# A change to a kernel

A Trainium2 kernel in raw Bass. Each change is traced through the code before it is run; then its result is given, and at the end why.

## The inputs

From the reference program:

~~~python
D_MODEL = 1024
BATCH = 1
SEQ = 1024
DEPTH = 1
N_META = 16
D_INNER = 2 * D_MODEL
D_ATTN = D_INNER // 4
D_CONV = D_INNER // 4
D_SSM = D_INNER // 2
ATTN_HEADS = 4
ATTN_QK_DIM = D_ATTN // (2 * ATTN_HEADS)
ATTN_V_DIM = 2 * ATTN_QK_DIM
SCONV_WIDTH = 3
SSM_HEAD_DIM = 64
SSM_HEADS = D_SSM // SSM_HEAD_DIM
SSM_GROUPS = 4
SSM_STATE = 128
SSM_CONV_WIDTH = 4
SSM_CONV_DIM = D_SSM + 2 * SSM_GROUPS * SSM_STATE
CHUNK = 128
N_PAD = CHUNK - N_META
NORM_EPS = 1e-5
MASK_VALUE = -1e30
IN_SPLIT_SIZES = (D_ATTN, D_ATTN, D_ATTN, D_ATTN,
                  D_CONV, D_CONV, D_CONV, D_CONV,
                  D_SSM, SSM_CONV_DIM, SSM_HEADS)
N_IN = sum(IN_SPLIT_SIZES)
IN_SPLIT_POINTS = tuple(int(s) for s in np.cumsum(IN_SPLIT_SIZES)[:-1])
kernel_name = "hybrid_diffattn_shortconv_ssd_meta"
_drawn_inputs = setup_inputs
def setup_inputs(seed: int = 0) -> dict:
    key = jax.random.key(seed)
    ks = jax.random.split(key, 16)
    nrm = jax.random.normal
    dt0 = jnp.exp(jax.random.uniform(ks[11], (DEPTH, SSM_HEADS), minval=math.log(1e-3), maxval=math.log(1e-1)))
    return {
        "x": nrm(ks[0], (BATCH, SEQ, D_MODEL), jnp.float32),
        "meta_tokens": nrm(ks[1], (N_META, D_MODEL), jnp.float32),
        "norm_w": 1.0 + 0.02 * nrm(ks[2], (DEPTH, D_MODEL), jnp.float32),
        "w_in": nrm(ks[3], (DEPTH, D_MODEL, N_IN), jnp.float32) * D_MODEL ** -0.5,
        "w_out": nrm(ks[4], (DEPTH, D_INNER, D_MODEL), jnp.float32) * D_INNER ** -0.5,
        "attn_lambda": 0.1 * nrm(ks[5], (DEPTH, 4, ATTN_QK_DIM), jnp.float32),
        "attn_norm_w": 1.0 + 0.02 * nrm(ks[6], (DEPTH, ATTN_V_DIM), jnp.float32),
        "sconv_w": nrm(ks[7], (DEPTH, SCONV_WIDTH, D_CONV), jnp.float32) * SCONV_WIDTH ** -0.5,
        "ssm_conv_w": nrm(ks[8], (DEPTH, SSM_CONV_WIDTH, SSM_CONV_DIM), jnp.float32) * SSM_CONV_WIDTH ** -0.5,
        "ssm_conv_b": 0.02 * nrm(ks[9], (DEPTH, SSM_CONV_DIM), jnp.float32),
        "ssm_a_log": jnp.log(jax.random.uniform(ks[10], (DEPTH, SSM_HEADS), minval=1.0, maxval=16.0)),
        "ssm_dt_bias": dt0 + jnp.log(-jnp.expm1(-dt0)),
        "ssm_d": 1.0 + 0.02 * nrm(ks[12], (DEPTH, SSM_HEADS), jnp.float32),
        "ssm_norm_w": 1.0 + 0.02 * nrm(ks[13], (DEPTH, D_SSM), jnp.float32),
        "final_norm_w": 1.0 + 0.02 * nrm(ks[14], (D_MODEL,), jnp.float32),
    }
def setup_inputs(seed=0):
    import zlib
    import numpy as np
    out = dict(_drawn_inputs(seed))
    spreads = {}
    factors = {'norm_w': 2.699,
     'attn_lambda': 23.9,
     'attn_norm_w': 64.0,
     'ssm_conv_b': 29.152,
     'ssm_d': 64.0,
     'ssm_norm_w': 39.976,
     'final_norm_w': 8.251}
    for name, (base, spread) in spreads.items():
        noise = np.random.default_rng([zlib.crc32(name.encode()), seed]).standard_normal(out[name].shape)
        drawn = base * np.exp(spread * noise) if base else spread * noise
        out[name] = __import__('jax').numpy.asarray(drawn.astype(out[name].dtype))
    for name, factor in factors.items():
        out[name] = (out[name] * factor).astype(out[name].dtype)
    return out
~~~

## The kernel

This version passes the check below. Parts that the changes do not touch are left out, as marked.

~~~python
import math
from contextlib import ExitStack
import numpy as np
import concourse.bass as bass
from concourse import mybir
F32 = mybir.dt.float32
F32R = mybir.dt.float32r
BF16 = mybir.dt.bfloat16
ALU = mybir.AluOpType
ACT = mybir.ActivationFunctionType
AX = mybir.AxisListType
P = 128
D = 1024
T = 1024
META = 16
L = META + T
PIECES = 3
PW = 348
LP = L
KD = D // P
HEADS = 4
QK = 64
QB = T // P
CH = QB + 1
SH = 16
R = SH // HEADS
HD = 64
GW = R * HD
# ... lines 29 to 31 left out
HALF = D // 2
# ... lines 33 to 62 left out
def first_piece(t):
    return FIRST_OF[t]
# ... lines 65 to 70 stand in the diff
    n = 0
    for t in tiles:
        units[n] += [("load", t + 2, d), ("split", t + 1, d)]
        if t == TXS0:
            units[n].append(("params", 0, d))
        for tc in range(len(COLS[t])):
            p = first_piece(t) + tc
            units[n].append(("project", (p, 0), d))
# ... lines 79 to 109 left out
def schedule(last):
    out = []
    def add(name, arg=0, d=0):
        if not (last and d):
            out.append((name, arg, d))
# ... lines 115 to 185 left out
    units[-1].append(("split", TCB, 0))
    units += [[]] * PAUSE
    conv, jobs = half_pieces([TCB, TCC, TCH, TGC], 0)
    jobs = [(n + len(units), job) for n, job in jobs]
# ... lines 190 to 197 stand in the diff
        units += conv
        jobs.pop()
    else:
# ... lines 201 to 206 stand in the diff
            add("chunk", c)
        if 1 <= c - 2 < CH:
# ... lines 209 to 219 stand in the diff
        if c - 1 < CH:
            add("scan", c - 1)
            if 0 < c < CH - 1:
# ... lines 223 to 237 stand in the diff
    add("store_ssm")
    spare(9)
# ... lines 240 to 248 left out
LAST_FILL = (1,) * 9 + (0, 0)
BODY = schedule(False)
# ... lines 251 to 268 stand in the diff
    def begin(self, i):
        if self.before is None:
# ... lines 271 to 282 left out
def build(nc, x, meta_tokens, norm_w, w_in, w_out, attn_lambda, attn_norm_w, sconv_w, ssm_conv_w,
# ... lines 284 to 287 left out
    w_out_rows = w_out.rearrange("a k n -> (a k) n")
    with ExitStack() as ctx:
        def sb(name, shape, dt=F32):
            return ctx.enter_context(nc.sbuf_tensor(name, shape, dt))
        def sem(name):
            return ctx.enter_context(nc.semaphore(name))
# ... lines 294 to 298 left out
        q_hl = sb("q_hl", [P, 4, T], F32R)
# ... lines 300 to 302 left out
        def part(n):
# ... lines 304 to 308 left out
        v_t = part(LP)
# ... lines 310 to 317 left out
        raw = part(3 + LP)
        h_res = work[:, 0:QB * D].rearrange("p (t d) -> p t d", t=QB)
        assert OB == 4 and QB * D <= taken[0] <= 8324
# ... lines 321 to 324 left out
        ring = [[flat[:, at + HALF * m:at + HALF * (m + 1)] for m in range(4)]
                for flat, at in ((k_flat, 0), (q_flat, 0), (q_flat, 4 * HALF), (hi_flat, 0), (lo_flat, 0))]
# ... lines 327 to 333 stand in the diff
        v_blk = conv_b_s[:, 0:QB * P].rearrange("p (n k) -> p n k", n=QB)
        conv_u = sb("conv_u", [P, 2 + LP])
        gate = conv_u[:, 2:2 + LP]
        conv_g = sb("conv_g", [P, LP])
        a_t = conv_g[:, 0:QB * P].rearrange("p (n k) -> p n k", n=QB)
# ... lines 339 to 342 left out
        lm_buf = sb("lm_buf", [P, 3 + LP])
        lmat = lm_buf[:, 0:2 * R * P].rearrange("p (b r n) -> p b r n", b=2, r=R)
        raws = [raw, lm_buf[:, :]]
        xdt = sb("xdt", [P, 2, GW])
        xdd = sb("xdd", [P, 2, GW])
        xd = sb("xd", [P, 2, GW])
# ... lines 349 to 357 left out
        ys = sb("ys", [P, 2, T])
        w_raw_flat = w_raw[:, :, :, :].rearrange("p b k n -> p (b k n)")
# ... lines 360 to 369 stand in the diff
        ident = sb("ident", [P, P])
        ident_b = sb("ident_b", [P, P], BF16)
# ... lines 372 to 376 left out
        rows = conv_g[:, 0:P]
        w_dt = conv_g[:, P:P + KD * SH].rearrange("p (k n) -> p k n", k=KD)
# ... lines 379 to 474 left out
        raw_free = sem("raw_free")
        thc_ok = sem("thc_ok")
        conv_ok = sem("conv_ok")
        v_tr = sem("v_tr")
# ... lines 479 to 498 left out
        convg_ok = sem("convg_ok")
        convg_st = sem("convg_st")
        acum_in = [sem("acum_in0"), sem("acum_in1")]
        seg_ok = sem("seg_ok")
# ... lines 503 to 508 left out
        scan_done = sem("scan_done")
# ... lines 510 to 517 left out
        y_tr = sem("y_tr")
        ys_ok = sem("ys_ok")
# ... lines 520 to 530 stand in the diff
        wo_lo_ok = sem("wo_lo_ok")
        out_k = sem("out_k")
# ... lines 533 to 552 left out
        def y_of(n):
            p, j = n // KS, n % KS
            if n < EARLY:
                return y_early[n]
            if p == M_S2:
                return s2[j]
            if p in (M_S1, M_S3, M_S4):
                return s_tmp[j % 4]
            k_set, half = {M_11: (0, 0), M_12: (1, 0), M_22: (1, 1)}[p]
# ... lines 562 to 570 stand in the diff
            x_tiles = x_rows.rearrange("(t p) d -> p t d", p=P)
            def load_y(k_set, j, half, dst=None):
                k = (SET1, SET2)[k_set][j]
                cols = slice(half * HALF, (half + 1) * HALF)
# ... lines 575 to 596 stand in the diff
                            eng.wait_ge(piece_done, it * PPI + first_piece(a - 2) + 2)
                        else:
# ... lines 599 to 601 left out
                        eng.dma_start(w_raw[:, a % 2, :, :], w_in_t[:, :, bass.ds(it * by + at, P)]).then_inc(w_in_ok[a % 2], 16)
                    elif step == "x_load":
                        n = META if a == 0 else P
                        src = meta_tokens if a == 0 else x_rows[(a - 1) * P:a * P, :]
                        eng.dma_start(x_buf[a][0:n, 0:D], src).then_inc(x_in[a], 16)
# ... lines 607 to 626 left out
                    elif step == "conv" and a == 4:
                        eng.wait_ge(convg_ok, it + 2)
                        eng.dma_start(y_dram[bass.ds(it * P + HEADS * P, P), :], conv_y[:, :]).then_inc(convg_st, 16)
                    elif step == "decay":
                        eng.wait_ge(seg_ok, it * QB + max(a - 2, 0) + 1)
# ... lines 632 to 635 left out
                    elif step == "store_ssm":
                        eng.wait_ge(ys_ok, it * QB + QB + 1)
                        for t in range(2):
                            eng.dma_start(y_dram[bass.ds(it * GW + (2 * HEADS + t) * P, P), :], ys[:, t, :]).then_inc(ssm_st, 16)
                    elif step == "out_load":
                        if a == 0:
                            eng.wait_ge(attn_st, 16 * HEADS + 16)
                            eng.wait_ge(v_tr, HEADS + 1)
                            eng.wait_ge(w_lo_ok, HEADS * NT + 2)
# ... lines 645 to 663 stand in the diff
            def load_x(n, m):
                eng.dma_start(h_res[:, 4 * n:4 * n + 4, m * HALF:(m + 1) * HALF],
                              x_tiles[:, 4 * n:4 * n + 4, m * HALF:(m + 1) * HALF]).then_inc(x_res[n][m], 16)
            load_x(0, 0)
            for j in range(KS):
                if j == 5:
                    eng.wait_ge(convg_st, 16 * HEADS + 16)
                if j == 6:
# ... lines 672 to 706 stand in the diff
                eng.dma_start(out_rows[t * P:(t + 1) * P, :], h_res[:, t, :]).then_inc(out_st, 16)
            eng.wait_ge(out_st, 16 * QB)
        @block.gpsimd
        def _(eng):
# ... lines 711 to 726 left out
            eng.memset(v_meta[:, :], 0.0).then_inc(consts, 1)
# ... lines 728 to 740 stand in the diff
                        eng.tensor_tensor(w_lo[:, a % 2, ks, :], w_raw[:, a % 2, ks, :],
                                          w_hi[:, a % 2, ks, :].bitcast(F32), ALU.subtract).then_inc(w_lo_ok, 1)
# ... lines 743 to 745 left out
                    elif step == "w_dt":
                        eng.wait_ge(wd_hi_ok, 1)
                        eng.tensor_tensor(wd[:, :, SH:2 * SH], w_dt, wd[:, :, 0:SH].bitcast(F32), ALU.subtract).then_inc(wd_lo_ok, 1)
# ... lines 749 to 751 left out
                    elif step == "chunk" and a < CH - 1:
                        n = META if a == 0 else P
                        eng.wait_ge(xdt_ok, it * CH + a + 1)
                        eng.wait_ge(scan_done, it * CH + max(a - 1, 0) + 1)
                        eng.tensor_tensor(xdd[0:n, a % 2, :].rearrange("p (r d) -> p r d", r=R),
                                          xdt[0:n, a % 2, :].rearrange("p (r d) -> p r d", r=R),
# ... lines 758 to 762 left out
                                          sg[:, 4, a, :].unsqueeze(2).to_broadcast([P, R, HD]), ALU.mult).then_inc(sd_ok, 1)
# ... lines 764 to 782 stand in the diff
        @block.scalar
        def _(eng):
            def high_y(n):
                p, j = n // KS, n % KS
                if n >= RING:
                    q, at = (n - RING) // KS, (n - RING) % KS
                    if at < KS - max(JOINT[q], 1):
                        eng.wait_ge(out_k, sum(KS - max(JOINT[r], 1) for r in range(q)) + at + 1)
                    else:
                        eng.wait_ge(out_bank, 4 * q + 4)
                if p == M_11:
                    eng.wait_ge(ya_in[j], 16)
                elif p == M_12:
                    eng.wait_ge(ya_in[j], 32)
                elif p < M_22:
# ... lines 798 to 818 stand in the diff
                        if steps is AHEAD and a == TV:
                            free = FIRST.index(first_piece(TQ) + NQ - 1) + 1
# ... lines 821 to 828 left out
                    elif step == "x_square":
# ... lines 830 to 833 left out
                        eng.activation((th_tile, conv_y)[a % 2][0:n, 0:D], x_buf[a][0:n, 0:D], ACT.Square, accum_out=ss[0:n, a:a + 1]).then_inc(x_sq, 1)
# ... lines 835 to 856 left out
                    elif step == "piece":
# ... lines 858 to 861 left out
                        src = pb[o % 2][:, 0:cb - ca]
                        if t != TCH:
                            eng.wait_ge(piece_done, it * PPI + o + 2)
                        if t == TQ:
                            eng.wait_ge(s_done, it * 2 * QB + 1)
                            to = slice(ca - META, cb - META)
                            eng.mul(q_hi[0][0:QK, to], src[0:QK, :], QK ** -0.5)
                            eng.mul(q_hi[1][QK:P, to], src[QK:P, :], QK ** -0.5).then_inc(qk_hi_ok, 1)
# ... lines 870 to 872 left out
                        elif t == TK:
                            eng.wait_ge(s_done, it * 2 * QB + 1)
                            eng.copy(k_st[0][0:QK, cols], src[0:QK, :])
# ... lines 876 to 881 stand in the diff
                            eng.copy(conv_b_s[:, cols], src).then_inc(bank_free[a % 2], 1)
                        elif t == TCC:
                            eng.wait_ge(convg_ok, it + 1)
                            eng.wait_ge(attn_st, it * 16 + 32)
                            eng.copy(conv_u[:, 2 + ca:2 + cb], src).then_inc(bank_free[a % 2], 1)
                        elif t in (TG, TGC):
                            eng.activation(th_piece[:, a % 2, 0:cb - ca], src, ACT.Tanh, scale=0.5).then_inc(th_ok, 1)
                        elif TXS0 <= t <= TC:
                            eng.wait_ge(raw_free, it * 4 + t - TXS0 + 1)
                            if t == TXS1:
                                eng.wait_ge(scan_done, it * CH + 1)
                            eng.copy(raws[(t - TXS0) % 2][:, 3 + ca:3 + cb], src).then_inc(bank_free[a % 2], 1)
                    elif step == "gate_taps":
                        n = a - TXS0
                        eng.wait_ge(raw_free, it * 4 + n + 3)
                        dst = (xs[:, 0, :], xs[:, 1, :], b_t, c_t)[n]
                        eng.wait_ge(conv_ok, it * 4 + n + 1)
                        eng.activation(th_tile[:, :], dst, ACT.Tanh, scale=0.5).then_inc(thc_ok, 1)
# ... lines 900 to 923 left out
                    elif step == "decay":
                        eng.wait_ge(seg_ok, it * QB + a + 1)
# ... lines 926 to 930 left out
                    elif step == "norm":
# ... lines 932 to 934 left out
                        eng.activation(th_tile[:, 0:GW], y_n[:, a % 2, :], ACT.Square, accum_out=z_ss[:, a % 2:a % 2 + 1]).then_inc(z_sq, 1)
                        eng.wait_ge(z_rs_ok, n)
                        eng.activation(y_n[:, a % 2, :], y_n[:, a % 2, :], ACT.Copy, scale=z_rs[:, a % 2:a % 2 + 1]).then_inc(y_n_ok, 1)
                    elif step == "ssm_out":
# ... lines 939 to 942 left out
                        for t in range(2):
# ... lines 944 to 950 stand in the diff
            iteration(-1, AHEAD)
            for i in range(0, HEADS - 1):
                iteration(i, BODY)
            iteration(HEADS - 1, LAST)
            def square(t, second):
                at = slice(0, HALF) if (t < 4) != second else slice(HALF, D)
                eng.wait_ge(h_ok, 4 * (((1, 5), (4, 6))[t // 4][second]) + t % 4 + 1)
                count = f_order.index((t, second))
# ... lines 959 to 961 left out
                eng.activation(th_tile[:, 0:HALF], h_res[:, t, at], ACT.Square, accum_out=f_ss[:, n:n + 1]).then_inc(f_sq, 1)
            def finish(t):
                at = slice(0, HALF) if t < 4 else slice(HALF, D)
                eng.wait_ge(f_rs_ok, t + 1)
# ... lines 966 to 973 stand in the diff
                if n == M_22 * KS + 2:
# ... lines 975 to 982 left out
        def _(eng):
# ... lines 984 to 991 left out
            def low_y(n):
                at = ring[n % RING]
                eng.wait_ge(y_hi_ok, n + 1)
                eng.tensor_tensor(at[1], y_of(n), at[0].bitcast(F32), ALU.subtract).then_inc(y_lo_ok, 1)
# ... lines 996 to 1005 stand in the diff
                    elif step == "x_mean":
                        n = META if a == 0 else P
                        eng.wait_ge(x_sq, a + 1)
                        eng.tensor_scalar(ms[0:n, a:a + 1], ss[0:n, a:a + 1], 1.0 / D, EPS, ALU.mult, ALU.add).then_inc(x_ms, 1)
                    elif step == "x_scale":
# ... lines 1011 to 1014 left out
                        eng.scalar_tensor_tensor(x_buf[a][0:n, 0:D], x_buf[a][0:n, 0:D], rs[0:n, a:a + 1], norm_row[0:n, :], ALU.mult, ALU.mult).then_inc(x_n, 1)
                    elif step == "x_low":
                        ca, cb = token_cols(a)
                        eng.wait_ge(u_hi_ok, a + 1)
                        eng.tensor_tensor(u_lo[:, :, ca:cb], u_ps[a % 2].rearrange("p (k n) -> p k n", k=KD)[:, :, 0:cb - ca],
                                          u_hi[:, :, ca:cb].bitcast(F32), ALU.subtract).then_inc(u_lo_ok, 1)
# ... lines 1021 to 1034 left out
                    elif step == "dt_piece":
                        eng.wait_ge(dt_pe, a + 1)
                        src = dt_ps[a]
                        lo = META if a == 0 else 0
                        hi = min(L - a * PW, PW)
                        at = a * PW + P - META
                        if a == 0:
                            eng.tensor_copy(dt_rows[:, 0:META], src[0:2 * SH, 0:META])
                        eng.tensor_copy(dt_rows[:, at + lo:at + hi], src[0:2 * SH, lo:hi]).then_inc(dt_row_ok, 1)
# ... lines 1044 to 1067 left out
                    elif step == "dt_stat":
# ... lines 1069 to 1073 left out
                        eng.tensor_tensor(stat[:, 2, :, :], stat[:, 4, :, :], stat[:, 1, :, :], ALU.subtract).then_inc(stat_x, 1)
# ... lines 1075 to 1107 left out
                    elif step == "piece":
# ... lines 1109 to 1112 left out
                        src = pb[o % 2][:, 0:cb - ca]
# ... lines 1114 to 1136 left out
                    elif step == "taps":
# ... lines 1138 to 1140 left out
                        src = raws[n % 2]
# ... lines 1142 to 1203 left out
                    elif step == "conv":
# ... lines 1205 to 1214 left out
                        else:
                            for b in range(2):
                                eng.wait_ge(bank_free[b], it * (PPI // 2) + (PPI + 1 - b) // 2 + 1)
                            eng.scalar_tensor_tensor(conv_y[:, :], conv_y[:, :], 0.5, conv_g[:, META:L], ALU.mult, ALU.mult).then_inc(convg_ok, 1)
                    elif step == "decay":
                        eng.wait_ge(acum_in[a % 2], it * 64 + 16 * ((a + 1) // 2))
                        eng.wait_ge(scan_done, it * CH + max(a - 1, 0) + 1)
# ... lines 1222 to 1224 left out
                        ins.then_inc(seg_ok, 1)
                    elif step == "chunk":
# ... lines 1227 to 1229 left out
                        eng.wait_ge(scan_done, it * CH + max(a - 1, 0) + 1)
# ... lines 1231 to 1239 left out
                        if a > 0:
                            eng.wait_ge(l_ok, it * QB + a)
                            eng.wait_ge(scan_done, it * CH + a + 1)
# ... lines 1243 to 1251 left out
                    elif step == "scan":
                        b = a % 2
                        eng.wait_ge(scan_done, it * CH + a + 2)
# ... lines 1255 to 1282 left out
            own.end()
            def sums(n):
# ... lines 1285 to 1291 stand in the diff
                        eng.wait_ge(scan_done, HEADS * CH + 1)
                    eng.wait_ge(ya_in[j], 64 + (16 if j < EARLY else 0))
                    own(eng, eng.tensor_tensor(s_tmp[j % 4], a21, a22, ALU.add))
                    eng.tensor_tensor(s2[j], s_tmp[j % 4], a11, ALU.subtract).then_inc(s_ok, 1)
                elif p == M_S1:
                    eng.tensor_tensor(s_tmp[j % 4], a21, a22, ALU.add).then_inc(s_ok, 1)
# ... lines 1298 to 1308 stand in the diff
                h = h_res[:, 4 * n + t, m * HALF:(m + 1) * HALF]
                for q in range(p):
                    if ADDED[q] == ADDED[p]:
                        eng.wait_ge(h_ok, 4 * q + t + 1)
                eng.tensor_tensor(h, ps[:, BANKS[p][t], :], h, ALU.add).then_inc(h_ok, 1)
            def first_half(t):
                at = slice(0, HALF) if t < 4 else slice(HALF, D)
                eng.wait_ge(f_sq, f_order.index((t, 0)) + 1)
                eng.tensor_scalar(f_m0[:, t:t + 1], f_ss[:, t:t + 1], 1.0 / D, EPS, ALU.mult, ALU.add).then_inc(f_m0_ok, 1)
                eng.tensor_tensor(h_res[:, t, at], h_res[:, t, at], w_fin[:, at], ALU.mult).then_inc(hw_ok, 1)
            def mean(t):
                eng.wait_ge(f_sq, f_order.index((t, 1)) + 1)
                eng.wait_ge(f_m0_ok, t + 1)
                eng.scalar_tensor_tensor(f_ms[:, t:t + 1], f_ss[:, QB + t:QB + t + 1], 1.0 / D, f_m0[:, t:t + 1], ALU.mult, ALU.add).then_inc(f_ms_ok, 1)
            def finish(t):
                at = slice(HALF, D) if t < 4 else slice(0, HALF)
                eng.wait_ge(f_rs_ok, t + 1)
                eng.scalar_tensor_tensor(h_res[:, t, at], h_res[:, t, at], f_rs[:, t:t + 1], w_fin[:, at], ALU.mult, ALU.mult).then_inc(f_ok, 1)
            for n in range(5, 7 * KS):
                p, j = n // KS, n % KS
                if p >= M_S2 and j == 0:
                    sums(n)
# ... lines 1331 to 1343 stand in the diff
                    elif p == M_S1:
                        eng.wait_ge(x_res[1][0], 16)
                    elif p == M_S3:
                        eng.wait_ge(x_res[1][1], 16)
                    elif p == M_22:
# ... lines 1349 to 1366 left out
        def _(eng):
# ... lines 1368 to 1372 left out
            eng.sem_inc(raw_free, 1)
# ... lines 1374 to 1382 left out
            def multiply(n, t, begins, ends):
                hi_y, lo_y, hi_w, lo_w = ring[n % RING]
                at = slice(t * P, (t + 1) * P)
                terms = [(hi_y, hi_w), (hi_y, lo_w), (lo_y, hi_w)]
                for m, (y, w) in enumerate(terms):
                    ins = eng.matmul(ps[:, BANKS[n // KS][t], :], y[:, at], w, start=(begins and m == 0),
                                     stop=(ends and m == 2), skip_group_check=True)
# ... lines 1390 to 1399 stand in the diff
                for t in range(4):
                    if j == 0 and p >= M_S2:
                        q = max(q for q in range(p) if BANKS[q] == BANKS[p])
                        eng.wait_ge(h_ok, 4 * q + t + 1)
                    ins = multiply(n, t, j == 0 and p in BEGINS, j == KS - 1)
# ... lines 1405 to 1407 left out
            def out_slots(first, last):
                for n in range(first, last):
                    p, j = n // KS, n % KS
                    joint = JOINT[p]
                    if j < KS - joint:
                        ins = out_slot(n)
                        if j < KS - 1:
                            ins.then_inc(out_k, 1)
                    elif j == KS - 1:
                        for m in range(n - joint + 1, n + 1):
                            slot_ready(m)
                        for t in range(4):
                            for m in range(n - joint + 1, n + 1):
                                ins = multiply(m, t, False, m == n)
                            ins.then_inc(out_bank, 1)
# ... lines 1423 to 1428 stand in the diff
                        ca, cb = COLS[t][tc]
                        if (tc, h) == (0, 0):
                            if t in SHARED:
                                eng.wait_ge(w_lo2_ok, it * len(SHARED) + SHARED.index(t) + 1)
# ... lines 1433 to 1490 left out
                    elif step == "turn_v":
# ... lines 1492 to 1499 left out
                        turn(o_ps[0:META, 0:P], v_t[:, 0:META]).then_inc(v_tr, 1)
# ... lines 1501 to 1558 left out
                    elif step == "z":
                        p = PZ + a - 1
                        ca, cb = token_cols(a)
                        if a == 1:
                            eng.wait_ge(w_lo_ok, it * NT + TZ0 + 3)
                            eng.wait_ge(w_lo2_ok, it * len(SHARED) + SHARED.index(TZ1) + 1)
# ... lines 1565 to 1572 left out
                    elif step == "scan":
# ... lines 1574 to 1585 left out
                        if a < CH - 1:
                            eng.wait_ge(xdd_ok, it * (CH - 1) + a + 2)
                            eng.wait_ge(x_free, it * CH + a + 2)
                            ins = eng.matmul(st_ps[:, 0:GW], b_n[0:n, b, :], xdd[0:n, b, :], start=True, stop=True)
                        ins.then_inc(scan_done, 1)
                    elif step == "out_begin":
# ... lines 1592 to 1598 stand in the diff
                        turn(yt_ps[:, 0:P], y_n[:, a % 2, 0:P])
                        turn(yt_ps[:, P:2 * P], y_n[:, a % 2, P:2 * P]).then_inc(y_tr, 1)
            iteration(-1, AHEAD)
# ... lines 1602 to 1608 stand in the diff
            eng.wait_ge(ys_ok, HEADS * QB + 1)
            out_slots(KS, 7 * KS)
_INS = ["x", "meta_tokens", "norm_w", "w_in", "w_out", "attn_lambda", "attn_norm_w", "sconv_w", "ssm_conv_w",
        "ssm_conv_b", "ssm_a_log", "ssm_dt_bias", "ssm_d", "ssm_norm_w", "final_norm_w"]
def kernel(**inputs):
# ... lines 1614 to 1617 left out
    for name in _INS:
        a = np.ascontiguousarray(inputs[name])
        arrays[f"in_{name}"] = a
        args.append(nc.dram_tensor(f"in_{name}", a.shape, mybir.dt.from_np(a.dtype), kind="ExternalInput").ap())
    args.append(nc.dram_tensor("out_0", (1, T, D), F32, kind="ExternalOutput").ap())
    args.append(nc.dram_tensor("y_scratch", (2 * D, T), F32, kind="Internal").ap())
    args.append(nc.dram_tensor("acum_scratch", (SH, CH * P), F32, kind="Internal").ap())
# ... lines 1625 to 1627 left out
~~~

## The check

Each version is built for the chip and then run in the instruction-level simulator with its race detector on. The run must end, and the outputs must be finite and agree with the reference within bounds. A version can fail by a data race, a semaphore race, a deadlock, NaN or inf, wrong values, a read of memory that it has not written, or a refusal by the build. The simulator fills memory that was never written with NaN and refuses most reads of bytes that still belong to an earlier tile. The race detector takes semaphore waits and drains, with what follows from them, as order. Queue order serves between TensorE's matmuls and transposes, except in the row-tile case below; on another engine it does not order a compute instruction's write after an earlier compute instruction's read, whatever the distance. It also counts as data races, when nothing orders them, two engines on one PSUM bank and 32-partition quadrant, reads included; two matmuls from different row tiles of one tiling mode into one bank and quadrant; and two Pool instructions in which different Q7 cores both read or both write the same 16 partitions, the cores being counted from each operand's start partition. A wait on an engine's compute instruction covers its earlier compute instructions. Most reads of SBUF or PSUM bytes last written under another tensor's name are refused, padding included.

## Change 1, to the kernel above

~~~diff
--- before.py
+++ after.py
@@ -65,6 +65,21 @@
 def tile_of(p):
     return WHOSE[p]
 R_CW, R_CB, R_SW, R_SN, R_AN, R_END = 0, 64, 80, 92, 100, 101
+SET1 = (0, 1, 2, 3, 4, 5, 6, 8)
+SET2 = (9, 10, 11, 12, 13, 7, 14, 15)
+KS = len(SET1)
+(M_11, M_12, M_S2, M_S1, M_S3, M_S4, M_22) = range(7)
+X_BANKS, Y_BANKS = (2, 3, 6, 5), (0, 1, 4, 7)
+BANKS = (X_BANKS, Y_BANKS, X_BANKS, X_BANKS, Y_BANKS, X_BANKS, Y_BANKS)
+BEGINS = (M_11, M_12, M_S3)
+ADDED = ((0, 0), (0, 0), (1, 0), (1, 1), (1, 1), (0, 1), (1, 0))
+JOINT = (0, 0, 2, 0, 0, 0, 3)
+RING = 5
+CHUNKS = 8
+EARLY = 4
+BLOCKS = ((0, 0), (1, 0), "T2", "T1", "T3", (1, 1), "T4")
+SUMS = ("T1", "T2", "T3", "T4")
+T_PAIRS = ((0, 1, 2), (3, 4, 5), (6, 7), ())
 def half_pieces(tiles, d):
     units = [[] for _ in range(sum(len(COLS[t]) for t in tiles) * 2)]
     jobs = []
@@ -190,8 +205,8 @@
     if last:
         for n in range(len(conv)):
             if ("split", TGC, 0) in conv[n]:
-                for j in range(2):
-                    conv[n + 2 * j].append(("out_load", j, 0))
+                for j in range(EARLY):
+                    conv[n + j].append(("out_load", j, 0))
                 conv[-5].append(("out_slot", 0, 0))
                 conv[-2].append(("out_slot", 1, 0))
                 break
@@ -201,6 +216,16 @@
         units += conv + half_pieces([TQ, TK, TV], 1)[0]
     slots = LAST_FILL if last else SCAN_FILL
     fill, spare = filler(units, jobs, sum(slots))
+    def t_sums(c, part):
+        if last or not 1 <= c <= 9:
+            return
+        a, at = (c - 1) // 3, (c - 1) % 3
+        if at == 0 and part == 0:
+            add("t_load", a)
+        elif at == 1 or at == 2 and part == 0:
+            add("t_sum", (a, part if at == 1 else 3))
+        elif at == 2 and part == 2:
+            add("t_store", a)
     for c in range(1, CH + 3):
         f = [slots[c - 1] * w for w in SCAN_SPLIT]
         if c < CH:
@@ -209,11 +234,12 @@
             add("norm", c - 2)
         if last and c == CH + 1:
             spare(9)
+            for j in range(EARLY, KS):
+                add("out_load", j)
             add("conv", 4)
-            for j in range(3, 6):
-                add("out_load", j)
             add("out_slot", 3)
             add("out_slot", 4)
+        t_sums(c, 0)
         fill(f[0])
         if not (last and c == CH):
             spare(SCAN_SPARE[0])
@@ -223,15 +249,15 @@
                 add("carry", c)
         if c + 1 < CH:
             add("decay", c + 1)
+        t_sums(c, 1)
         fill(f[1])
         if not (last and c == CH):
             spare(SCAN_SPARE[1])
         if 1 <= c - 2 < CH:
             add("ssm_out", c - 2)
+        t_sums(c, 2)
         fill(f[2])
         spare(SCAN_SPARE[2])
-        if c == CH - 1 and last:
-            add("out_load", 2)
         if c == CH and last:
             add("out_slot", 2)
             add("out_begin", 0)
@@ -251,18 +277,6 @@
 LAST = schedule(True)
 AHEAD = ahead()
 DVE_OWN = 76
-SET1 = (0, 1, 2, 3, 4, 5, 6, 8)
-SET2 = (9, 10, 11, 12, 13, 7, 14, 15)
-KS = len(SET1)
-(M_11, M_12, M_S2, M_S1, M_S3, M_S4, M_22) = range(7)
-X_BANKS, Y_BANKS = (2, 3, 6, 5), (0, 1, 4, 7)
-BANKS = (X_BANKS, Y_BANKS, X_BANKS, X_BANKS, Y_BANKS, X_BANKS, Y_BANKS)
-BEGINS = (M_11, M_12, M_S3)
-ADDED = ((0, 0), (0, 0), (1, 0), (1, 1), (1, 1), (0, 1), (1, 0))
-JOINT = (0, 0, 2, 0, 0, 0, 3)
-RING = 5
-CHUNKS = 8
-EARLY = 3
 class Chain:
     def __init__(self, sem, per):
         self.sem, self.per, self.base, self.n, self.before = sem, per, 0, 0, None
@@ -327,7 +341,9 @@
         assert len(ring) == RING
         y_sets = [u[:, :, :].rearrange("p k n -> p (k n)")[:, 0:KS * T].rearrange("p (j n) -> p j n", j=KS).bitcast(F32)
                   for u in (u_hi, u_lo)]
-        y_early = [v_t[:, 0:HALF], v_t[:, HALF:2 * HALF], raw[:, 0:HALF]]
+        y_early = [v_t[:, 0:HALF], v_t[:, HALF:2 * HALF], raw[:, 3:3 + HALF], raw[:, 3 + HALF:3 + 2 * HALF]]
+        t_buf = dict(zip(("T1", "T2", "T3", "T4"), y_early))
+        t_dram = nc.dram_tensor("t_scratch", (len(SUMS) * KS * P, HALF), F32, kind="Internal").ap()
         th_tile = sb("th_tile", [P, LP])
         th_piece = sb("th_piece", [P, 2, T // 2])
         conv_b_s = sb("conv_b_s", [P, LP])
@@ -360,10 +376,8 @@
         acum_flat = acum_b[:, :, :, :].rearrange("p b r n -> p (b r n)")
         chunks = [w_raw_flat[:, HALF * n:HALF * (n + 1)] for n in range(4)]
         chunks += [acum_flat[:, 0:HALF], acum_flat[:, HALF:2 * HALF], th_piece[:, 0, :], th_piece[:, 1, :]]
-        t2 = [buf[:, HALF * n:HALF * (n + 1)] for buf in (conv_u, conv_b_s, conv_g, lm_buf) for n in range(2)]
-        s2 = [ys[:, n, HALF * m:HALF * (m + 1)] for n in range(2) for m in range(2)]
-        s2 += [buf[:, :, :].rearrange("p b n -> p (b n)") for buf in (xdt, xdd, xd)] + [th_tile[:, HALF:2 * HALF]]
-        s_tmp = [h_res[:, n, HALF:D] for n in range(4)]
+        s2 = [buf[:, HALF * n:HALF * (n + 1)] for buf in (conv_u, conv_b_s, conv_g, lm_buf) for n in range(2)]
+        s_tmp = [ys[:, n, HALF * m:HALF * (m + 1)] for n in range(2) for m in range(2)]
         norm_row = gate[:, 0:D]
         x_buf = [acum_b[:, :, :, :].rearrange("p b r n -> p (b r n)"), prob[0], prob[1], xs_flat[:, 0:LP], xs_flat[:, LP:2 * LP],
                  raw[:, 3:3 + LP], lm_buf[:, 3:3 + LP], ys[:, 0, :], ys[:, 1, :]]
@@ -520,11 +534,10 @@
         ssm_st = sem("ssm_st")
         ya_in = [sem(f"ya_in{j}") for j in range(KS)]
         wc_in = [sem(f"wc_in{c}") for c in range(CHUNKS)]
-        t1_ok = sem("t1_ok")
-        t2_ok = sem("t2_ok")
+        t_in = sem("t_in")
+        t_ok = sem("t_ok")
+        t_st = sem("t_st")
         s_ok = sem("s_ok")
-        t_ok = sem("t_ok")
-        wo_lo_first = sem("wo_lo_first")
         y_hi_ok = sem("y_hi_ok")
         wo_hi_ok = sem("wo_hi_ok")
         y_lo_ok = sem("y_lo_ok")
@@ -562,9 +575,7 @@
             return y_sets[k_set][:, j, half * HALF:(half + 1) * HALF]
         def w_of(n):
             p, j = n // KS, n % KS
-            if p == M_S2:
-                return t2[j]
-            return chunks[(2 * n if p < M_S2 else (p + 1) * KS + j) % CHUNKS]
+            return chunks[n % CHUNKS]
         block = ctx.enter_context(nc.Block())
         @block.sync
         def _(eng):
@@ -575,22 +586,25 @@
                 if dst is None:
                     dst = y_sets[k_set][:, j, cols]
                 eng.dma_start(dst, y_dram[k * P:(k + 1) * P, cols]).then_inc(ya_in[j], 16)
-            def load_w(m, k_set, j, half):
-                k = (SET1, SET2)[k_set][j]
-                eng.dma_start(chunks[m % CHUNKS], w_out_rows[k * P:(k + 1) * P, half * HALF:(half + 1) * HALF]).then_inc(wc_in[m % CHUNKS], 16)
-            def load_first(j):
-                if j < EARLY:
-                    load_y(0, j, 0, y_early[j])
+            def load_w(n):
+                p, j = n // KS, n % KS
+                if n >= CHUNKS:
+                    eng.wait_ge(wo_lo_ok, n - CHUNKS + 1)
+                if BLOCKS[p] in SUMS:
+                    row = (SUMS.index(BLOCKS[p]) * KS + j) * P
+                    src = t_dram[row:row + P, :]
                 else:
-                    load_y(0, j, 0)
-                if 2 * j >= CHUNKS:
-                    eng.wait_ge(wo_lo_first, j - CHUNKS // 2 + 1)
-                    eng.wait_ge(t1_ok, j - CHUNKS // 2 + 1)
-                load_w(2 * j, 0, j, 0)
-                load_w(2 * j + 1, 0, j, 1)
+                    k_set, half = BLOCKS[p]
+                    k = (SET1, SET2)[k_set][j]
+                    src = w_out_rows[k * P:(k + 1) * P, half * HALF:(half + 1) * HALF]
+                eng.dma_start(chunks[n % CHUNKS], src).then_inc(wc_in[n % CHUNKS], 16)
+            def t_count(it):
+                return sum(len(T_PAIRS[h]) for h in range(it))
             def iteration(i, steps):
                 for step, a, d in steps:
                     it = i + d
+                    if step in ("t_load", "t_sum", "t_store") and (a[0] if step == "t_sum" else a) >= len(T_PAIRS[it]):
+                        continue
                     if step == "load":
                         at, by = TILES[a]
                         if a - 2 in SHARED:
@@ -645,19 +659,33 @@
                             eng.wait_ge(raw_free, HEADS * 4 + 2)
                             eng.wait_ge(convg_st, 16 * HEADS)
                             eng.wait_ge(ssm_st, 32 * (HEADS - 1) + 16)
-                        if a == 2:
-                            eng.wait_ge(seg_ok, HEADS * QB + 1)
-                        if a == 3:
+                        if a == EARLY:
                             eng.wait_ge(piece_done, HEADS * PPI + 1)
                             for b in range(2):
                                 eng.wait_ge(bank_free[b], HEADS * PPI // 2 + 1)
-                        load_first(a)
+                            eng.wait_ge(seg_ok, HEADS * QB + 1)
+                        load_y(0, a, 0, y_early[a] if a < EARLY else None)
+                        load_w(a)
+                    elif step == "t_load":
+                        n = t_count(it) + a
+                        j = T_PAIRS[it][a]
+                        eng.wait_ge(v_tr, it + 2)
+                        eng.wait_ge(raw_free, it * 4 + 5)
+                        eng.wait_ge(t_st, 64 * n) if n else None
+                        for name, k_set, half in (("T1", 0, 1), ("T3", 0, 0), ("T2", 1, 1), ("T4", 1, 0)):
+                            k = (SET1, SET2)[k_set][j]
+                            eng.dma_start(t_buf[name], w_out_rows[k * P:(k + 1) * P, half * HALF:(half + 1) * HALF]).then_inc(t_in, 16)
+                    elif step == "t_store":
+                        n = t_count(it) + a
+                        j = T_PAIRS[it][a]
+                        eng.wait_ge(t_ok, 4 * n + 4)
+                        for m, name in enumerate(SUMS):
+                            row = (m * KS + j) * P
+                            eng.dma_start(t_dram[row:row + P, :], t_buf[name]).then_inc(t_st, 16)
             iteration(-1, AHEAD)
             for i in range(0, HEADS - 1):
                 iteration(i, BODY)
             iteration(HEADS - 1, LAST)
-            for j in range(6, KS):
-                load_first(j)
             eng.wait_ge(y_gated, HEADS * QB + 1)
             eng.wait_ge(scan_done, HEADS * CH + 1)
             eng.wait_ge(y_lo_ok, EARLY)
@@ -672,35 +700,22 @@
                     eng.wait_ge(ssm_st, 32 * HEADS + 16)
                 eng.wait_ge(ya_in[j], 16)
                 load_y(1, j, 0)
-                if j < 4:
-                    eng.wait_ge(wo_lo_first, j + 5)
-                    eng.wait_ge(t1_ok, j + 5)
-                else:
-                    eng.wait_ge(wo_lo_ok, j - 3)
-                load_w(2 * KS + 2 * j, 1, j, 0)
-                if j >= 4:
-                    eng.wait_ge(t2_ok, j - 3)
-                load_w(2 * KS + 2 * j + 1, 1, j, 1)
+                load_w(KS + j)
+            eng.wait_ge(t_st, 64 * KS)
             for j in range(KS):
                 eng.wait_ge(ya_in[j], 32)
                 load_y(0, j, 1)
                 load_y(1, j, 1)
                 if j < EARLY:
                     load_y(0, j, 0)
+                load_w(M_S2 * KS + j)
             load_x(1, 0)
             eng.wait_ge(convg_st, 16 * HEADS + 16)
             eng.dma_start(w_fin, final_norm_w.partition_broadcast(P)).then_inc(fin_in, 16)
-            load_x(1, 1)
-            for n, (k_set, half) in ((M_S1, (1, 1)), (M_S3, (0, 0)), (M_S4, (1, 1)), (M_22, (1, 0))):
-                for j in range(KS):
-                    if n == M_S1:
-                        eng.wait_ge(wo_lo_ok, 4 + j // 2 + 1) if j % 2 == 0 else eng.wait_ge(t2_ok, 4 + j // 2 + 1)
-                    else:
-                        eng.wait_ge(wo_lo_ok, (n - 2) * KS + j + 1)
-                    load_w((n + 1) * KS + j, k_set, j, half)
-                if n == M_S4:
-                    eng.wait_ge(y_lo_ok, M_22 * KS)
-                    load_x(0, 1)
+            for n in range(M_S1 * KS, 7 * KS):
+                if n % KS == 4 and n // KS in (M_S1, M_S3):
+                    load_x(*ADDED[M_S1 if n // KS == M_S1 else M_S4])
+                load_w(n)
             for t in range(QB):
                 eng.wait_ge(f_ok, t + 1)
                 eng.wait_ge(f0_ok, t + 1)
@@ -728,13 +743,11 @@
             eng.wait_ge(consts, 8)
             def power(n, to, of, rows_=P, w=1):
                 return eng.tensor_tensor(to[0:rows_, n:n + w], of[0:rows_, n:n + w], m_half[0:rows_, 0:w], ALU.pow)
-            def low_w(n):
-                at = ring[n % RING]
-                eng.wait_ge(wo_hi_ok, n + 1)
-                eng.tensor_tensor(at[3], w_of(n), at[2].bitcast(F32), ALU.subtract).then_inc(wo_lo_ok, 1)
             def iteration(i, steps):
                 for step, a, d in steps:
                     it = i + d
+                    if step in ("t_load", "t_sum", "t_store") and (a[0] if step == "t_sum" else a) >= len(T_PAIRS[it]):
+                        continue
                     if step == "split_low" or step == "split" and not (steps is AHEAD and a < 2):
                         eng.wait_ge(w_hi_ok, it * NT + a + 1)
                         ks = slice(KD // 2 if a in SHARED or step == "split_low" else 0, KD)
@@ -764,19 +777,20 @@
                     elif step == "norm":
                         eng.wait_ge(z_ms_ok, it * QB + a + 1)
                         power(a % 2, z_rs, z_ms).then_inc(z_rs_ok, 1)
+                    elif step == "t_sum":
+                        a, m = a
+                        n = sum(len(T_PAIRS[h]) for h in range(it)) + a
+                        name = SUMS[m]
+                        x, y = ((t_buf["T1"], t_buf["T3"]), (t_buf["T2"], t_buf["T1"]), (t_buf["T2"], t_buf["T3"]), (t_buf["T4"], t_buf["T2"]))[m]
+                        if m == 0:
+                            eng.wait_ge(t_in, 64 * n + 64)
+                        else:
+                            eng.wait_ge(t_ok, 4 * n + m)
+                        eng.tensor_tensor(t_buf[name], x, y, ALU.subtract).then_inc(t_ok, 1)
             iteration(-1, AHEAD)
             for i in range(0, HEADS - 1):
                 iteration(i, BODY)
             iteration(HEADS - 1, LAST)
-            eng.wait_ge(convg_ok, HEADS + 1)
-            for j in range(KS):
-                for m in (2 * j, 2 * j + 1):
-                    eng.wait_ge(wc_in[m % CHUNKS], 16 * (m // CHUNKS + 1))
-                if j == 6:
-                    eng.wait_ge(scan_done, HEADS * CH + 1)
-                eng.tensor_tensor(t2[j], chunks[(2 * j + 1) % CHUNKS], chunks[2 * j % CHUNKS], ALU.subtract).then_inc(t1_ok, 1)
-            for n in range(KS, 7 * KS):
-                low_w(n)
             for t in range(QB):
                 eng.wait_ge(f_ms_ok, t + 1)
                 power(t, f_rs, f_ms).then_inc(f_rs_ok, 1)
@@ -798,21 +812,13 @@
                     eng.wait_ge(s_ok, (p - M_S2) * KS + j + 1)
                 eng.copy(ring[n % RING][0], y_of(n)).then_inc(y_hi_ok, 1)
             def high_w(n):
-                p, j = n // KS, n % KS
-                if p in (M_11, M_12):
-                    m = 2 * n
-                    eng.wait_ge(wc_in[m % CHUNKS], 16 * (m // CHUNKS + 1))
-                elif p == M_S2:
-                    eng.wait_ge(t2_ok, j + 1)
-                elif p == M_S4:
-                    m = (p + 1) * KS + j
-                    eng.wait_ge(wc_in[m % CHUNKS], 16 * (m // CHUNKS + 1))
-                else:
-                    eng.wait_ge(t_ok, (M_S1, M_S3, M_22).index(p) * KS + j + 1)
+                eng.wait_ge(wc_in[n % CHUNKS], 16 * (n // CHUNKS + 1))
                 eng.copy(ring[n % RING][2], w_of(n)).then_inc(wo_hi_ok, 1)
             def iteration(i, steps):
                 for step, a, d in steps:
                     it = i + d
+                    if step in ("t_load", "t_sum", "t_store") and (a[0] if step == "t_sum" else a) >= len(T_PAIRS[it]):
+                        continue
                     if step == "split":
                         b = a % 2
                         free = it * PPI + {0: -NGC, 1: 0, TCB: PZ + QB, TCC: PZ + QB}.get(a, first_piece(max(a - 1, 0)))
@@ -876,6 +882,8 @@
                             eng.copy(k_st[1][QK:P, cols], src[QK:P, :]).then_inc(qk_hi_ok, 1)
                         elif t == TV:
                             eng.wait_ge(v_tr, it + 1)
+                            if it > 0:
+                                eng.wait_ge(t_st, 64 * sum(len(T_PAIRS[h]) for h in range(it)))
                             eng.copy(v_t[:, cols], src).then_inc(bank_free[o % 2], 1)
                         elif t == TCB:
                             eng.wait_ge(convg_ok, it + 1)
@@ -944,7 +952,7 @@
                             ins = eng.activation(ys[:, t, (a - 1) * P:a * P], yt_ps[:, t * P:(t + 1) * P], ACT.Copy, scale=par_sn[:, t:t + 1])
                         ins.then_inc(ys_ok, 1)
                     elif step == "out_slot":
-                        if a >= EARLY:
+                        if a >= 3:
                             eng.wait_ge(piece_done, HEADS * PPI + 1)
                         high_y(a)
                         high_w(a)
@@ -966,8 +974,12 @@
                 eng.wait_ge(hw_ok, t + 1)
                 eng.activation(h_res[:, t, at], h_res[:, t, at], ACT.Copy, scale=f_rs[:, t:t + 1]).then_inc(f0_ok, 1)
             for n in range(5, 7 * KS):
-                high_y(n)
-                high_w(n)
+                if n // KS == M_S2:
+                    high_w(n)
+                    high_y(n)
+                else:
+                    high_y(n)
+                    high_w(n)
                 if n == M_S1 * KS + 4:
                     for t in range(4):
                         square(t, 0)
@@ -996,10 +1008,12 @@
             def low_w(n):
                 at = ring[n % RING]
                 eng.wait_ge(wo_hi_ok, n + 1)
-                eng.tensor_tensor(at[3], w_of(n), at[2].bitcast(F32), ALU.subtract).then_inc(wo_lo_first, 1)
+                eng.tensor_tensor(at[3], w_of(n), at[2].bitcast(F32), ALU.subtract).then_inc(wo_lo_ok, 1)
             def iteration(i, steps):
                 for step, a, d in steps:
                     it = i + d
+                    if step in ("t_load", "t_sum", "t_store") and (a[0] if step == "t_sum" else a) >= len(T_PAIRS[it]):
+                        continue
                     if step == "parameters":
                         eng.wait_ge(par_tr, 1)
                         own(eng, eng.tensor_copy(par[:, :], o_ps[:, 0:R_END]))
@@ -1285,7 +1299,6 @@
                 p, j = n // KS, n % KS
                 a11, a21 = y_sets[0][:, j, 0:HALF], y_sets[0][:, j, HALF:T]
                 a12, a22 = y_sets[1][:, j, 0:HALF], y_sets[1][:, j, HALF:T]
-                c = ((p + 1) * KS + j) % CHUNKS
                 if p == M_S2:
                     if j == 0:
                         eng.wait_ge(ssm_st, 32 * HEADS + 16)
@@ -1298,11 +1311,6 @@
                 elif p in (M_S3, M_S4):
                     eng.wait_ge(s_ok, j + 1)
                     eng.tensor_tensor(s_tmp[j % 4], a22 if p == M_S3 else a12, s2[j], ALU.subtract).then_inc(s_ok, 1)
-                if p in (M_S1, M_S3, M_22):
-                    eng.wait_ge(t2_ok, j + 1)
-                    eng.wait_ge(wc_in[c], 16 * (((p + 1) * KS + j) // CHUNKS + 1))
-                    x, y = (t2[j], chunks[c]) if p == M_S3 else (chunks[c], t2[j])
-                    eng.tensor_tensor(chunks[c], x, y, ALU.subtract).then_inc(t_ok, 1)
             def add_bank(p, t):
                 eng.wait_ge(out_bank, 4 * p + t + 1)
                 n, m = ADDED[p]
@@ -1331,13 +1339,7 @@
                 if p >= M_S2 and j + 1 < KS:
                     sums(n + 1)
                 low_y(n)
-                if p == M_11:
-                    low_w(n)
-                elif p == M_12:
-                    m = 2 * n + 1
-                    eng.wait_ge(wc_in[m % CHUNKS], 16 * (m // CHUNKS + 1))
-                    eng.wait_ge(t1_ok, j + 1)
-                    eng.tensor_tensor(t2[j], chunks[m % CHUNKS], t2[j], ALU.subtract).then_inc(t2_ok, 1)
+                low_w(n)
                 if p >= M_12 and j == (2 if p == M_S1 else 4):
                     if p == M_12:
                         eng.wait_ge(x_res[0][0], 16)
@@ -1390,10 +1392,7 @@
                 return ins
             def slot_ready(n):
                 eng.wait_ge(y_lo_ok, n + 1)
-                if n < KS:
-                    eng.wait_ge(wo_lo_first, n + 1)
-                else:
-                    eng.wait_ge(wo_lo_ok, n - KS + 1)
+                eng.wait_ge(wo_lo_ok, n + 1)
             def out_slot(n):
                 p, j = n // KS, n % KS
                 slot_ready(n)
@@ -1423,6 +1422,8 @@
             def iteration(i, steps):
                 for step, a, d in steps:
                     it = i + d
+                    if step in ("t_load", "t_sum", "t_store") and (a[0] if step == "t_sum" else a) >= len(T_PAIRS[it]):
+                        continue
                     if step == "project":
                         p, h = a
                         t, tc = tile_of(p)
@@ -1592,7 +1593,7 @@
                         eng.wait_ge(x_free, HEADS * CH + 1)
                         eng.wait_ge(state_ok, HEADS * (CH - 1) + 1)
                         eng.wait_ge(y_gated, HEADS * QB)
-                        out_slots(0, EARLY)
+                        out_slots(0, 3)
                     elif step == "ssm_out":
                         eng.wait_ge(y_n_ok, it * QB + a)
                         eng.wait_ge(ys_ok, it * QB + a)
@@ -1602,7 +1603,7 @@
             for i in range(0, HEADS - 1):
                 iteration(i, BODY)
             iteration(HEADS - 1, LAST)
-            out_slots(EARLY, KS)
+            out_slots(3, KS)
             for b in range(2):
                 eng.wait_ge(bank_free[b], HEADS * PPI // 2 + 1)
             eng.wait_ge(y_gated, HEADS * QB + 1)
~~~

### Trace

1. Hunks in diff order.
 - Constants move up. `EARLY` goes 3 to 4; `BLOCKS`, `SUMS` and `T_PAIRS` are new.
 - Schedule: `out_load` 0..3 go in the conv units and 4..7 before `conv 4`. `t_load`/`t_sum`/`t_store` are added at c=1..9 of body heads.
 - Buffers: `y_early` has four halves (`v_t`, `raw[:,3:]`), aliased as `t_buf`; DRAM `t_scratch`; `s2` moves to the old `t2` places, `s_tmp` to `ys`.
 - Semaphores: `t1_ok`, `t2_ok`, `wo_lo_first` go; `t_in`, `t_ok` (reused), `t_st` serve the T sums.
 - `w_of` is `chunks[n % CHUNKS]`.
 - Sync: new `load_w(n)`, T loads and stores, new tail order.
 - GpSimd: does the T sums, loses `low_w`.
 - Scalar: `high_w` waits only on `wc_in`; TV pieces wait on `t_st`; in pass `M_S2` the tail calls `high_w` before `high_y`.
 - Vector: all `low_w`; chunk subtractions removed from `sums`.
 - Tensor: `slot_ready` waits `wo_lo_ok` n+1; ranges use 3.

2. T algebra. Loads are T1=B12, T3=B11, T2=B22, T4=B21. Sums give T1=B12-B11, T2=B22-T1, T3=T2-B11=B22-B12, T4=B21-T2. The old code formed `chunks - t2` = B22-T2 = T1 in S1, `t2 - chunks` = T2-B11 in S3, and B21-T2 in 22. `BLOCKS` picks T2, T1, T3, (1,1), T4 in pass order. The values agree.

3. T semaphores. Pair n=0: four DMAs bring `t_in` to 64, and sum 0 waits 64. Sums 1..3 wait `t_ok` 1, 2, 3. The store waits 4 and brings `t_st` to 64. Pair 1 waits `t_st` 64 before loading and its sum waits `t_in` 128. Last pair n=7: `t_in` 512, `t_ok` 32, `t_st` 512. The tail waits `t_st, 64 * KS` = 512 before reading `t_dram`. All waits are on full counts and no later DMA can fill them.

4. Is `t_buf` free when loaded? `v_tr, it + 2` matches the old `HEADS + 1` at it=3. `raw_free, it*4 + 5`: tile n+2 waits n+3 to reuse the buffer of tile n, so 5 means tile 2, the last user of `raw`, was consumed. The next TV write waits `t_st` 192, 384 or 512. The TXS0 write to `raw` follows that on the scalar queue. `raw[:, 0:3]` stays untouched.

5. Can that TV wait deadlock? If scalar met TV before the c=9 `norm` step, gpsimd's `norm` would sit before the last `t_sum`. TV is the last tile in `units`, but `SCAN_FILL` is left out, so its place in the loop cannot be counted. The printed lines show no cycle.

6. Early output loads. `out_load 0` keeps its waits, so chunks 0..3 (`w_raw`) are covered. `out_load 4` waits `piece_done`, both `bank_free` and `seg_ok` before `acum_flat`, `th_piece` and the `u` sets are written. SET1 rows 3, 4..6 and 8 are covered by `attn_st` 80, `convg_st` 64 and `ssm_st` 112. `load_x(0, 0)` follows `y_lo_ok, EARLY` = 4.

7. Chunk reuse. `load_w(8)` waits `wo_lo_ok` 1, `load_w(16)` waits 9, `load_w(55)` waits 48. `high_w(n)` waits `wc_in[n % 8]` at 16*(n//8+1): 16, 32, 48 for n=0, 8, 16. Vector's `low_w(n)` follows `high_w(n)` through `wo_hi_ok`, so `wo_lo_ok` also covers the scalar read.

8. New homes of `s2` and `s_tmp`. At j=0 `sums` waits `ssm_st` 144 and `scan_done` 37. Sync issues the last SSM store after its `conv 4` step, which waited `convg_ok` 5, so vector's last read of `conv_g` is covered, and `ys` has been stored. For `s_tmp` reuse at `sums(28)`, the old reader is `low_y(24)`. `low_y(26)` waited on `high_y(26)`, which waited on `s_ok` from `sums(26)`, issued after `low_y(24)`. That chain orders the write.

9. The swapped calls at n//KS == M_S2. The ring has five slots, and `high_w(n)` writes `ring[n % RING][2]`. Which line waits for slot n-5 to be consumed? Only `high_y(n)` has it: `eng.wait_ge(out_k, ...)`, or `out_bank`. The whole of `high_w` is `eng.wait_ge(wc_in[n % CHUNKS], ...)` and the copy.

10. First trip, n=16, ring slot 1. The former occupant is n=11 (pass 1, at=3). In `high_y(16)` the count is 7 + 3 + 1 = 11, that is, the matmuls of slot 11 have finished. That wait now follows the copy. Before the copy scalar has passed:
 - `high_y(15)`, whose wait is for slot 10 (`out_k` 10);
 - `wc_in[0]` at 48, from `load_w(16)`, whose wait `wo_lo_ok` 9 covers `low_w(8)`.

 Does anything else imply slot 11? The sync lines between `load_x(0, 0)` and that load wait on `ya_in` up to 32, `t_st` 512, `convg_st`, `ssm_st` and `wo_lo_ok` up to 8, none of which comes from the matmuls of slot 11. So tensor's matmuls (`hi_y, hi_w` and `lo_y, hi_w`), which read `ring[1][2]`, and vector's `low_w(11)`, which reads `at[2].bitcast(F32)`, are both unordered with scalar's write.

11. Middle trip n=20, slot 0, former n=15, the last of pass 1. `high_y(20)` would wait `out_bank` 8; ahead of `high_w(20)` only slot 14 and `low_w(12)` are known. Last trip n=23: former slot 18, known slot 17 and `low_w(15)`. The same gap stands on all eight trips. Engines run independently and the Trainium skill's overview page says that unsynced access to the same memory is a real hazard. No printed line closes this.

12. Could the swap be needed or harmless? Outside M_S2 `high_y` still comes first, so the ring wait precedes both writes. Inside M_S2 the weight write is one slot early. The values may still be right when tensor runs ahead, but the detector judges by waits. No cycle arises from the swap, since `high_w(n)` needs only loads that depend on `low_w(n-8)`.

13. Weighing. The T-sum path, the early loads and the moved buffers close on printed waits. The TV placement is unprintable but only a possibility. The ring overwrite of `ring[n % RING][2]` at n=16 lacks order on every schedule, so a data race is the expected first failure.

Verdict before the run: it fails with a data race (chance of passing: 6 in 100).

### Result

The version failed with a data race.

~~~text
RaceCondition: Single-core race (core 0)
WRITE(q_hl) without proper synchronization with prior op READ(q_hl) which is PE instruction #5246, but this WRITE is only synchronized with PE instructions through #5234.
Prior Instruction I-11866 :  PE Matmult out=[dt.float32@ps_set+3584:[[4096, 128], [1, 512]]] in=[dt.float32r@q_hl_set+1024:[[4096, 128], [1, 512]], dt.float32r@q_hl_set+896:[[4096, 128], [1, 128]]] start_tensor_calc=False stop_tensor_calc=False tile_size=(128, 128) tile_position=(0, 0)  update:S[out_k]++1
Current Instruction I-2617 : ACT TensorCopy wait:S[wc_in0]>=48 out=[dt.float32r@q_hl_set+1024:[[4096, 128], [1, 512]]] in=[dt.float32@w_raw_set:[[2048, 128], [1, 512]]]  update:S[wo_hi_ok]++1
~~~

## Trying a fix

Steps 9 and 10 found this: the write of `q_hl` at 1024 on `wc_in0` 48 is `high_w(16)`, and PE #5246 is slot 11's last matmul. PE is known only to #5234, twelve matmuls or one slot earlier. Waiting for the ring slot before either copy keeps weights first.

~~~diff
--- before.py
+++ after.py
@@ -797,6 +797,5 @@
         @block.scalar
         def _(eng):
-            def high_y(n):
-                p, j = n // KS, n % KS
+            def ring_free(n):
                 if n >= RING:
                     q, at = (n - RING) // KS, (n - RING) % KS
@@ -805,4 +804,6 @@
                     else:
                         eng.wait_ge(out_bank, 4 * q + 4)
+            def high_y(n):
+                p, j = n // KS, n % KS
                 if p == M_11:
                     eng.wait_ge(ya_in[j], 16)
@@ -975,4 +976,5 @@
                 eng.activation(h_res[:, t, at], h_res[:, t, at], ACT.Copy, scale=f_rs[:, t:t + 1]).then_inc(f0_ok, 1)
             for n in range(5, 7 * KS):
+                ring_free(n)
                 if n // KS == M_S2:
                     high_w(n)
~~~

Every tail slot from 5 on now waits for the matmuls of slot n-5 before both copies, in either order. Slots 0 to 4 never needed that wait. Those matmuls need only copies, subtractions, loads and bank adds that themselves need no copy of slot n or later, so no cycle arises. The counts are unchanged. The remaining risk is a race that the first one hid, in the moved `s2`, `s_tmp` or the late `load_x` calls; their printed waits appear to close, so a pass is likely. Chance of passing: 87 in 100.

The patched version passed the check.

The pass confirms that one `ring_free(n)` ahead of both tail copies orders them after the former slot's matmuls. Tensor's matmuls of a slot themselves wait for `wo_lo_ok` of that slot, so the same wait also covers vector's `low_w` read. The patch cures the fault and adds no needless order: slots 0 to 4 follow no earlier ring slot and still do not wait for one. It gives up only the copy ahead of the ring wait; in `M_S2` the weights still go before the wait on `s_ok`. No other printed caller needs mending. The patched version was not run on a chip.

## Why change 1 failed

The rule comes from the check: a write needs waits or drains, with what follows from them, that order it after every earlier read of the same bytes by another engine. Before the change `high_y(n)` always ran first, so its ring wait protected `high_w(n)` too. The Trainium skill's overview also calls unsynced concurrent access to the same memory a real hazard. A chip could therefore multiply by overwritten weights (not run).

The trace in hindsight. The forecast before the first run was right, and steps 9 and 10 decided it.

Step 11 is false in "only slot 14 and `low_w(12)` are known". `high_y(19)` waits for `s_ok` 4 from `sums(19)`, which vector issues after `low_w(17)`, so `low_w(17)` is known. For n=23, "known slot 17 and `low_w(15)`" is too low in its second half: `high_y(22)` waits for `s_ok` 7 from `sums(22)`, issued after `low_w(20)`. The gap against vector's read exists only at n=16. The gap against the matmuls stands on all eight trips.

Step 5 left a deadlock open because `SCAN_FILL` is left out. The patched version keeps that TV wait and passed, which settles the doubt.

To carry over. When two calls on one engine are swapped, list the waits inside each and check whether the one now first relied on a wait in the other. Here the slot-free wait of a shared ring sat in only one of the two writers.
